# A change to a kernel

A Trainium2 kernel in Tile for eight cores. Each change is traced through the code before it is run; then its result is given, and at the end why.

## The inputs

From the reference program:

~~~python
D_MODEL = 1024
BATCH = 1
SEQ = 512
DEPTH = 2
D_MIX = D_MODEL
D_CONV = D_MIX // 2
CONV_WIDTH = 31
CONV_PAD = CONV_WIDTH // 2
HEAD_DIM = 64
N_Q_HEADS = (D_MIX - D_CONV) // HEAD_DIM
N_KV_HEADS = 2
GQA_GROUP = N_Q_HEADS // N_KV_HEADS
D_ATTN = N_Q_HEADS * HEAD_DIM
D_KV = N_KV_HEADS * HEAD_DIM
D_IN = 2 * D_CONV + D_ATTN + 2 * D_KV
WINDOW = 128
BLOCK = 128
D_FF = 2816
EPS = 1e-6
kernel_name = "hybrid_conformer_conv_swa_alibi_macaron"
_drawn_inputs = setup_float32
def setup_float32(seed: int = 0) -> dict:
    key = jax.random.key(0)
    ks = jax.random.split(key, 24)
    f32 = jnp.float32
    def nrm(k, shape, scale):
        return jax.random.normal(k, shape, f32) * scale
    def gain(k, shape):
        return 1.0 + 0.02 * jax.random.normal(k, shape, f32)
    return {
        "x": jax.random.normal(ks[0], (BATCH, SEQ, D_MODEL), f32),
        "ffn1_norm": gain(ks[1], (DEPTH, D_MODEL)),
        "ffn1_w_gate": nrm(ks[2], (DEPTH, D_MODEL, D_FF), D_MODEL ** -0.5),
        "ffn1_w_up": nrm(ks[3], (DEPTH, D_MODEL, D_FF), D_MODEL ** -0.5),
        "ffn1_w_down": nrm(ks[4], (DEPTH, D_FF, D_MODEL), D_FF ** -0.5),
        "mix_norm": gain(ks[5], (DEPTH, D_MODEL)),
        "w_in": nrm(ks[6], (DEPTH, D_MODEL, D_IN), D_MODEL ** -0.5),
        "conv_w": nrm(ks[7], (DEPTH, CONV_WIDTH, D_CONV), CONV_WIDTH ** -0.5),
        "conv_b": nrm(ks[8], (DEPTH, D_CONV), 0.01),
        "conv_ln_g": gain(ks[9], (DEPTH, D_CONV)),
        "conv_ln_b": nrm(ks[10], (DEPTH, D_CONV), 0.01),
        "attn_sink": nrm(ks[11], (DEPTH, N_Q_HEADS), 0.5),
        "out_norm_conv": gain(ks[12], (DEPTH, D_CONV)),
        "out_norm_attn": gain(ks[13], (DEPTH, D_ATTN)),
        "w_out": nrm(ks[14], (DEPTH, D_MIX, D_MODEL), D_MIX ** -0.5),
        "ffn2_norm": gain(ks[15], (DEPTH, D_MODEL)),
        "ffn2_w_gate": nrm(ks[16], (DEPTH, D_MODEL, D_FF), D_MODEL ** -0.5),
        "ffn2_w_up": nrm(ks[17], (DEPTH, D_MODEL, D_FF), D_MODEL ** -0.5),
        "ffn2_w_down": nrm(ks[18], (DEPTH, D_FF, D_MODEL), D_FF ** -0.5),
        "final_norm": gain(ks[19], (D_MODEL,)),
    }
def setup_float32(seed=0):
    import zlib
    import numpy as np
    out = dict(_drawn_inputs(seed))
    spreads = {}
    factors = {'ffn1_norm': 4.496,
     'conv_b': 3.895,
     'conv_ln_g': 12.707,
     'conv_ln_b': 27.69,
     'out_norm_conv': 18.704,
     'out_norm_attn': 16.702,
     'ffn2_norm': 7.03,
     'final_norm': 8.002}
    for name, (base, spread) in spreads.items():
        noise = np.random.default_rng([zlib.crc32(name.encode()), seed]).standard_normal(out[name].shape)
        drawn = base * np.exp(spread * noise) if base else spread * noise
        out[name] = __import__('jax').numpy.asarray(drawn.astype(out[name].dtype))
    for name, factor in factors.items():
        out[name] = (out[name] * factor).astype(out[name].dtype)
    return out
def setup_inputs():
    return {k: jnp.asarray(v).astype(jnp.bfloat16) for k, v in setup_float32(0).items()}
~~~

## The kernel

This version passes the check below. Parts that the changes do not touch are left out, as marked.

~~~python
import concourse.bass as bass
from concourse import mybir
BF = mybir.dt.bfloat16
F32 = mybir.dt.float32
I32 = mybir.dt.int32
ALU = mybir.AluOpType
ACTF = mybir.ActivationFunctionType
AX = mybir.AxisListType
D = 1024
SEQ = 512
NL = 2
C = 128
NC = 4
# ... lines 14 to 29 left out
        "conv_ln_g": (None, ALL),
        "conv_ln_b": (None, ALL),
        "attn_sink": (None, ALL),
        "out_norm_conv": (None, ALL),
        "out_norm_attn": (None, ALL),
        "w_out": (None, None, ALL),
    }
class Event:
    def __init__(self):
        self.t = None
class Plan:
# ... lines 41 to 60 stand in the diff
    def start(self, item):
        kind, a, b = item[4]
        if kind == "W":
            if a.t is None:
# ... lines 65 to 74 stand in the diff
            best = None
            for item in self.live:
                t = self.start(item)
                if t is None:
                    continue
                key = (t if item[4][0] == "E" else t - 1e-3, item[1], item[2])
                if best is None or key < best[0]:
                    best = (key, item, t)
            assert best is not None, [i[4] for i in self.live]
            t0 = best[2]
            pick = best
            for item in self.live:
                t = self.start(item)
                if t is not None and item[4][0] == "E" and best[1][4][0] == "E" and item[4][1] == best[1][4][1] and t <= t0 + 0.1:
                    key = (item[1], t, item[2])
# ... lines 90 to 108 stand in the diff
    return ("E", "V", 0.065 + cols * k)
def AC(cols):
    return ("E", "A", 0.09 + cols * 0.00084)
def wait(ev):
# ... lines 113 to 119 stand in the diff
        "sq": 512, "xsf": 512}
class Kernel:
    def __init__(self, tc, ins, outs, pool, work, psum):
        self.tc, self.nc, self.ins, self.out = tc, tc.nc, ins, outs[0]
        self.pool, self.work, self.psum = pool, work, psum
# ... lines 125 to 136 stand in the diff
        name, tag = tag, ALIAS.get(tag, tag)
        size = 2 if dt == BF else 4
        n = 1
        for d in shape[1:]:
            n *= d
        full = SIZE.get(tag)
        if full is None:
            full = 1024 if n >= 128 and dt == F32 and shape[1] != 384 else n * size
        t = self.work.tile([128, full // size], dt, name=name, tag=tag, bufs=bufs or BUFS.get(tag, 2))
        t = t[:shape[0], 0:n]
        if len(shape) == 3:
            t = t.rearrange("p (a b) -> p a b", a=shape[1])
# ... lines 149 to 169 stand in the diff
        if len(shape) == 3:
            t = t.rearrange("p (a b) -> p a b", a=shape[1])
        self.held.append((t, key))
        return t
    def drop(self, t):
# ... lines 175 to 186 stand in the diff
        self.sem_i += 1
# ... lines 188 to 194 stand in the diff
        i = self.nc.sync.dma_start(out=out, in_=in_)
        if len(self.loads) >= self.lag:
            self.tc.add_manual_dep(i.ins, self.loads[-self.lag].ins.name, mybir.DependencyInfo(mybir.DependencyClass.Sync, mybir.DependencyReason.DATA), reason="pace")
        self.loads.append(i)
    def load_ffn(self, l, n, first=False):
        nc, ins = self.nc, self.ins
        if n == 1 and l == 1:
            wg, wu, wd = self.w10
        elif n == 2 and l == 1:
            wg, wu, wd = self.w21
        else:
# ... lines 206 to 212 left out
        parts = []
        for q in range(2):
            s = slice(q * 4, q * 4 + 4)
            parts.append((wg[:, s, :], g[:, s, :]))
            parts.append((wu[:, s, :], u[:, s, :]))
        parts.append((wd[:, 0:1, :], d[0:128].rearrange("(k p) f -> p k f", p=128)))
        parts.append((wd[:, 1:2, :], d[128:256].rearrange("(k p) f -> p k f", p=128)))
        parts.append((wd[0:96, 2, :], d[256:352]))
        if first:
            return (wg, wu, wd), parts
        for o, i in parts:
            self.load(o, i)
        return wg, wu, wd
    def load_mix(self, l):
        nc, ins, pid = self.nc, self.ins, self.pid
        if l == 0:
            win = self.P([128, 8, 320], BF, f"win_{l}")
            wo = self.P([128, 8, 128], BF, f"wo_{l}")
        else:
            win, wo = self.wm[0]
# ... lines 233 to 238 left out
        self.load(wo[0:64], v[0])
        self.load(wo[64:128], v[1])
        return win, wo
    def setup(self):
        nc, ins, pid = self.nc, self.ins, self.pid
# ... lines 244 to 285 left out
        self.h2 = self.P([128, 544], BF, "h2")
        nc.vector.memset(self.h2[:], 0.0)
# ... lines 288 to 307 left out
        nc, ins, pid = self.nc, self.ins, self.pid
        par = self.par
        for i, (src, lo, n) in enumerate(((ins["mix_norm"], 0, 128), (ins["ffn2_norm"], 0, 128),
                                          (ins["ffn1_norm"][:, bass.ds(pid * 128, 128)], 0, 128), (ins["conv_b"], 0, 64),
                                          (ins["conv_ln_g"], 0, 64), (ins["conv_ln_b"], 0, 64),
                                          (ins["out_norm_conv"], 0, 64), (ins["out_norm_attn"], 64, 64))):
            nc.sync.dma_start(out=par[2 * i:2 * i + 2, lo:lo + n], in_=src[:, :])
        nc.sync.dma_start(out=self.cw[:, :, 0, :], in_=ins["conv_w"][:, 0:16].rearrange("l i c -> i l c"))
        nc.sync.dma_start(out=self.cw[0:15, :, 1, :], in_=ins["conv_w"][:, 16:31].rearrange("l i c -> i l c"))
        self.skb = self.P([128, 2], BF, "skb")
        nc.sync.dma_start(out=self.skb[:], in_=ins["attn_sink"].rearrange("l o -> (o l)").partition_broadcast(128))
        self.gfin = self.P([128, D], BF, "gfin")
    def setup2(self):
# ... lines 321 to 328 stand in the diff
        nc.vector.tensor_copy(pars[:], p)
        yield DV(4)
        nc.vector.tensor_scalar(pars[:, 8:12], pars[:, 8:12], 0.5, None, ALU.mult)
        self.drop(p)
        self.g_mix, self.g_f2, self.g_f1, self.cb, self.lng, self.lnb, self.onc, self.ona = [pars[:, 2 * i:2 * i + 2] for i in range(8)]
        self.sink = self.P([128, 2], F32, "sink")
# ... lines 335 to 342 stand in the diff
            yield DV(16)
            nc.vector.tensor_scalar(wt[:], pt, 0.5, None, ALU.mult)
            self.drop(pt)
            cd = self.P([128, 16, 64], BF, f"cd{l}")
            yield ("E", "P", 1.9)
            nc.gpsimd.tensor_tensor(cd[:], self.stack[:].unsqueeze(1).to_broadcast([128, 16, 64]),
                                    wt[:].unsqueeze(2).to_broadcast([128, 16, 64]), ALU.mult)
            self.cd.append(cd)
    def newton(self, v, n, tag, out):
        nc = self.nc
# ... lines 353 to 370 left out
        out.append(y)
    def rms_col(self, x, slot, n, tag, out):
        v = self.W([128, n], F32, f"{tag}v{n}")
        yield DV(n)
        self.nc.vector.tensor_copy(v, x)
        self.drop(slot)
        yield from self.newton(v, n, tag, out)
    def bcast(self, out, y, n=128):
        self.nc.tensor.matmul(out, y.to_broadcast([128, n]), self.ident16[:], start=True, stop=True)
    def rms(self, st, g, ev, out):
        nc = self.nc
# ... lines 382 to 390 stand in the diff
        yield from self.rms_col(p, p, k, "rm", y)
        yield from self.rowcast(y[0], k, out)
# ... lines 393 to 401 stand in the diff
        yield AC(k * C)
        self.nc.scalar.copy(rb, b)
        self.drop(b)
        out[0] = rb
        out[1] = y
    def rms_task(self, st, g, ev, prio):
        out = [None, None, Event()]
        def gen():
            yield from self.rms(st, g, ev, out)
            out[2].t = self.plan.now
        self.plan.spawn(gen(), prio)
        return out
    def start_loads(self):
        nc, ins, pid = self.nc, self.ins, self.pid
        x = ins["x"][0]
        g8 = self.P([8, 128], BF, "g8")
        w, parts = self.load_ffn(0, 1, first=True)
        wg, wu, wd = self.w21
        self.spare = wu[:].rearrange("p a b -> p (a b)")
        xt = [wd[:, 0, :], wd[:, 1, :], wd[:, 2, :], wg[:].rearrange("p a b -> p (a b)")[:, 0:D]]
        def lx(t, eng):
            eng.dma_start(out=xt[t], in_=x[t * 128:(t + 1) * 128])
        def lp(i, eng):
            eng.dma_start(out=parts[i][0], in_=parts[i][1])
# ... lines 426 to 431 left out
        lp(3, nc.scalar)
        lx(2, nc.sync)
        lp(4, nc.sync)
        lp(5, nc.sync)
        lp(6, nc.sync)
        lx(3, nc.sync)
        xo = self.spare[:, 2304:2816].rearrange("p (t f) -> p t f", t=NC)
        nc.sync.dma_start(out=xo, in_=x[:, bass.ds(pid * 128, 128)].rearrange("(t p) f -> p t f", p=128))
        return xt, g8, xo, w
    def start_x(self, t, xt, ev):
# ... lines 442 to 450 stand in the diff
            nc.vector.tensor_copy(self.g8c[:], p)
            self.drop(p)
            self.ss = self.P([128, NC], F32, "ss")
# ... lines 454 to 468 stand in the diff
        self.nc.vector.tensor_scalar(v, self.ss[:, t0:t0 + k], 1.0 / D, EPS, ALU.mult, ALU.add)
        y = []
        yield from self.newton(v, k, "rm", y)
        yield from self.rowcast(y[0], k, out)
    def pr(self, bufs, g):
        t0, n = g
        return bufs[t0 // 256][:, :, t0 % 256:t0 % 256 + n]
    def evict(self, p, hT, m, M, n, rb, ev, left, done):
        nc = self.nc
        yield wait(ev)
        gs = self.W([128, 2, n], F32, "gsc")
# ... lines 480 to 486 stand in the diff
        q = self.W([128, n], F32, "guq")
        yield DV(n)
        nc.vector.tensor_mul(q[:M], gs[:M, 0, :], gs[:M, 1, :])
        yield DV(n)
        nc.vector.scalar_tensor_tensor(hT[:M, m, :], th[:M], 1.0, q[:M], ALU.add, ALU.mult)
        left.append(m)
        if len(left) == 3:
            done.t = self.plan.now
    def ffn(self, w, xgs, g, ready, rout, pe, k_outer, prio, arrive, last):
        nc = self.nc
        wg, wu, wd = w
        n = g[1]
        yield wait(ready)
        yield wait(pe)
        xg = self.pr(xgs, g)
        hT = self.W([128, 3, n], BF, "hT")
        left, done = [], Event()
# ... lines 504 to 511 stand in the diff
                    for j, ww in enumerate((wg, wu)):
                        nc.tensor.matmul(ps[m][:M, j, :], ww[:, k, o:o + M], xg[:, k, :], start=k == 0 and j == 0, stop=k == 7,
                                         skip_group_check=True)
            for m, (o, M) in enumerate(MT):
# ... lines 516 to 523 stand in the diff
                        nc.tensor.matmul(p[:M, j, :], ww[:, k, o:o + M], xg[:, k, :], start=k == 0, stop=k == 7)
                self.plan.spawn(self.evict(p, hT, m, M, n, rout, rout[2], left, done), prio)
        pe2 = self.pe_turn()
        yield wait(done)
        if last:
            yield from self.last_down(wd, hT, g, arrive)
            return
        per = 512 // n
        pb = self.W([128, 8, n], BF, "pbx")
        state = []
        out = Event()
        def ev(oo, p):
            if oo % 2 == 0 or n == 256:
                yield AC(512)
                nc.scalar.copy(pb[:, per * oo:per * oo + per, :], p[:])
            else:
                yield DV(256)
# ... lines 541 to 553 stand in the diff
                for m, (_, M) in enumerate(MT):
                    nc.tensor.matmul(p[:, i, :], wd[:M, m, o * 128:(o + 1) * 128], hT[:M, m, :], start=m == 0, stop=m == 2)
            self.plan.spawn(ev(oo, p), prio)
        yield wait(out)
        yield from self.send(self.pr(self.R, g), pb, 0.73 * n / 128, arrive, rearrange="R p S f -> S p R f")
    def pe_turn(self):
        self.turn.t = self.plan.now
    def reduce(self, g, ev):
        nc = self.nc
        t0, n = g
        yield wait(ev)
        R, x = self.pr(self.R, g), self.x[:, t0:t0 + n]
# ... lines 566 to 568 left out
        t2 = self.W([128, 2, n], F32, "t2")
        yield DV(2 * n)
        nc.vector.tensor_add(t2, t1[:, 0:2, :], t1[:, 2:4, :])
        yield DV(n)
        nc.vector.tensor_add(t2[:, 0, :], t2[:, 0, :], t2[:, 1, :])
        yield DV(n)
        nc.vector.scalar_tensor_tensor(x, t2[:, 0, :], 0.25, x, ALU.mult, ALU.add)
    def gather(self, g, gain, l, xgs, st, ev, evs, prio):
        nc = self.nc
        t0, n = g
        x = self.x[:, t0:t0 + n]
        sq = self.W([128, n], BF, "sq")
        xs = self.W([128, n], BF, "xsend")
# ... lines 582 to 590 stand in the diff
            nc.scalar.copy(sr, p)
            self.drop(p)
            yield from self.send(st[0:8, t0:t0 + n], sr, 0.03, evs, repeat="R p f -> S (R p) f")
        yield AC(n)
        nc.scalar.activation(xs, x, ACTF.Copy, scale=gain[:, l:l + 1])
        self.plan.spawn(stat(), prio)
        yield from self.send(self.pr(xgs, g), xs, 0.73 * n / 128, ev, repeat="R p f -> S p R f")
    def win(self, l, g, ev, rout, done, prio):
        nc = self.nc
        t0, n = g
        k2 = n // C
# ... lines 602 to 616 stand in the diff
        yield wait(rout[2])
        rb, y = rout[0], rout[1]
        gt = self.W([64, n], F32, "gt")
        yield DV(n)
        nc.vector.tensor_mul(gt, p[64:128, 0, :], rb[64:128])
        ar = self.W([64, n], F32, "ar")
        yield DV(n)
        nc.vector.tensor_mul(ar, p[0:64, 0, :], rb[0:64])
        yield AC(n)
        nc.scalar.activation(gt, gt, ACTF.Tanh, scale=0.5)
        yield DV(n)
        nc.vector.scalar_tensor_tensor(self.qT[:, sl], p[0:64, 1, :], 0.125, rb[0:64], ALU.mult, ALU.mult)
        yield DV(n)
# ... lines 630 to 636 stand in the diff
        for i in range(k2):
            yield AC(64)
            nc.scalar.activation(self.v[:, t0 // C + i, :], v[:, i, :], ACTF.Copy, scale=y[:, i:i + 1])
        self.drop(v)
        done.t = self.plan.now
    def conv(self, l, g, ev, arrive):
# ... lines 643 to 664 stand in the diff
        nc.tensor.matmul(s[:, 1, :], self.onesf[0:64], sq, start=True, stop=True)
# ... lines 666 to 672 stand in the diff
        nc = self.nc
        lo, hi = max(b - 1, 0), min(b + 2, NC)
# ... lines 675 to 682 stand in the diff
        mx = self.W([128, 1], F32, "mx")
        yield DV(n)
        nc.vector.tensor_reduce(mx, s[:, :n], AX.X, ALU.max)
        nm = self.W([128, 1], F32, "nm")
        sk = self.sink[:, l:l + 1]
        yield DV(60)
        nc.vector.tensor_scalar(nm, mx, sk, -1.0, ALU.max, ALU.mult)
        pe = self.W([128, 384], BF, "pe")
# ... lines 691 to 697 stand in the diff
        dn = self.W([128, 1], F32, "dn")
        yield DV(60)
        nc.vector.tensor_scalar(dn, sm, es, 16.0, ALU.add, ALU.mult)
        rc = self.W([128, 1], F32, "rc")
        yield DV(1)
        nc.vector.reciprocal(rc, dn)
# ... lines 704 to 721 stand in the diff
        nc.scalar.activation(yt[64:128, off:off + C], po[64:128], ACTF.Copy, scale=self.ona[64:128, l:l + 1])
        yield AC(C)
        nc.scalar.activation(ysq[64:128, off:off + C], po[64:128], ACTF.Square)
        self.drop(po)
        done.t = self.plan.now
    def conv2(self, l, g, yt, ysq, ev, attn_done, arrY, arrS, prio):
        nc = self.nc
        t0, n = g
# ... lines 730 to 738 stand in the diff
        m = self.W([128, 2, k], F32, f"lnm{k}")
        yield DV(2)
        nc.vector.tensor_copy(m, q)
        self.drop(q)
        nv = self.W([128, k], F32, f"lnnv{k}")
        if k == 1:
            yield DV(60)
            nc.vector.scalar_tensor_tensor(nv, m[:, 0, :], m[:, 0, :], m[:, 1, :], ALU.mult, ALU.subtract)
        else:
            m2 = self.W([128, k], F32, "lnm2")
            yield DV(2)
            nc.vector.tensor_mul(m2, m[:, 0, :], m[:, 0, :])
            yield DV(2)
            nc.vector.tensor_sub(nv, m2, m[:, 1, :])
        ve = self.W([128, k], F32, f"lnve{k}")
        yield DV(1)
        nc.vector.tensor_scalar(ve, nv, -1.0, EPS, ALU.mult, ALU.max)
        out = []
        yield from self.newton(ve, k, "ln", out)
        y = out[0]
        my = self.W([128, k], F32, f"lnmy{k}")
# ... lines 760 to 767 stand in the diff
        for i in range(k):
            self.bcast(pr[:, 1, i * C:(i + 1) * C], my[:, i:i + 1], 64)
        z1 = self.W([64, n], F32, "z1")
        yield DV(n)
# ... lines 772 to 778 stand in the diff
        zz = self.W([64, n], F32, "zz")
        yield DV(n)
        nc.vector.tensor_scalar(zz, z1, self.lng[0:64, l:l + 1], self.lnb[0:64, l:l + 1], ALU.mult, ALU.add)
        yield DV(n)
        nc.vector.scalar_tensor_tensor(th, th, 1.0, zz, ALU.add, ALU.mult)
        for a in attn_done:
            yield wait(a)
# ... lines 786 to 794 stand in the diff
            nc.scalar.copy(sr, s)
            self.drop(s)
            yield from self.send(self.yst[0:16, t0:t0 + n], sr, 0.03, arrS, repeat="R p f -> S (R p) f")
        self.plan.spawn(stat(), prio)
        yield DV(n)
        nc.vector.tensor_scalar(yt[0:64, :], th, self.onc[0:64, l:l + 1], None, ALU.mult)
        yield from self.send(self.pr(self.Y, g), yt, 0.73 * n / 128, arrY, repeat="R p f -> S p R f")
    def wout(self, l, g, arrY, arrS, ev, evs, prio, last):
        nc = self.nc
        t0, n = g
        k = n // C
        wo, Y, st = self.wm[l][1], self.pr(self.Y, g), self.yst
        rr = self.W([128, 2, n], F32, "rr")
# ... lines 808 to 825 stand in the diff
                nc.scalar.copy(rr[:, a, :], b)
                self.drop(b)
# ... lines 828 to 850 stand in the diff
        yield DV(n)
        nc.vector.tensor_add(x, x, t2)
        if last:
            self.plan.spawn(self.last_x(g), prio + 5)
        yield from self.gather(g, self.g_f2, l, self.xgB, self.stB, ev, evs, prio)
    def last_down(self, wd, hT, g, arrive):
        nc = self.nc
        c = g[0] // C
# ... lines 859 to 878 stand in the diff
        k = n // C
        xs = self.W([128, 8, k, 16], BF, "xsf")
        yield AC(n)
        self.nc.scalar.copy(xs, self.x[:, t0:t0 + n].rearrange("p (k s q) -> p s k q", k=k, s=8))
        yield from self.send(self.Xr[:, :, t0 // C:t0 // C + k, :], xs, 0.1 * k, None, rearrange="R p S k q -> S p R k q")
# ... lines 884 to 892 stand in the diff
            yield PE(8 * MM)
            for r in range(4):
                nc.tensor.matmul(pf[f][:, r * 128:(r + 1) * 128], self.Xr[:, 4 * f + r, c, :], self.ident4[:],
                                 start=r == 0, stop=False, skip_group_check=True)
            nc.tensor.matmul(pf[f][:], self.sel16[:], self.Rf[c][:, f * 512:(f + 1) * 512], start=False, stop=True,
                             skip_group_check=True)
            yield AC(512)
            nc.scalar.activation(junk, pf[f][:], ACTF.Square, scale=0.25, accum_out=ss[:, f:f + 1])
        s1 = self.W([128, 1], F32, "s1f")
        yield DV(60)
# ... lines 903 to 911 left out
        for it, cc in enumerate((-3.0, -12.0)):
            t = self.W([16, 1], F32, f"ft{it}")
            yield DV(60)
            nc.vector.scalar_tensor_tensor(t, y, x, y, ALU.mult, ALU.mult)
            z = self.W([16, 1], F32, f"fz{it}")
            yield DV(1)
            nc.vector.scalar_tensor_tensor(z, t, cc, y, ALU.add, ALU.mult)
            y = z
        of = self.W([16, D], BF, "of")
        for f in range(2):
# ... lines 922 to 928 stand in the diff
        nc, tc = self.nc, self.tc
        self.pid = nc.partition_id()
        self.kv = self.pid // 4
        self.lag = 2
        two = range(2)
        self.xgA = [self.P([128, 8, 256], BF, f"xgA{c}") for c in two]
        self.xgB = [self.P([128, 8, 256], BF, f"xgB{c}") for c in two]
        self.xgC = [self.P([128, 8, 256], BF, f"xgC{c}") for c in two]
        self.R = [self.P([128, 8, 256], BF, f"R{c}") for c in two]
        self.Y = [self.P([128, 8, 256], BF, f"Y{c}") for c in two]
# ... lines 939 to 942 left out
        self.Xr = self.P([128, 8, NC, 16], BF, "Xr")
        self.Rf = [self.R[c // 2][:, (c % 2) * 4:(c % 2) * 4 + 4, :].rearrange("p a b -> p (a b)") for c in range(NC)]
        self.O = [self.xgC[c // 2][:, (c % 2) * 4:(c % 2) * 4 + 4, :].rearrange("p a b -> p (a b)") for c in range(NC)]
        self.qT = self.P([64, SEQ], BF, "qT")
        self.kT = self.P([64, SEQ], BF, "kT")
        self.v = self.P([128, NC, 64], BF, "v")
# ... lines 949 to 951 left out
        xt, self.g8, xo, w10 = self.start_loads()
        self.setup()
        self.load_params()
        shared = [t[:] for t in (*self.xgA, *self.xgB, *self.xgC, *self.R, *self.Y, self.yst, self.lnst, self.stA, self.stB,
                                 self.Xr)]
        with tc.collective(replica_groups=[list(range(8))], shared_outs=shared, sems=90) as cc:
# ... lines 958 to 962 left out
            with tc.manual_schedule(engines={ET.PE, ET.Activation, ET.DVE, ET.Pool}):
                self.flow(xt, xo, w1, w2)
    def flow(self, xt, xo, w1, w2):
        plan = self.plan
        G = {"01": (0, 256), "0": (0, 128), "1": (128, 128), "2": (256, 128), "3": (384, 128), "23": (256, 256)}
        E = {}
        def ev(name):
            return E.setdefault(name, Event())
        def startup():
            for t in range(NC):
                e = Event()
                e.t = (3.6, 4.4, 9.2, 12.2)[t]
                yield from self.start_x(t, xt, e)
                if t == 1:
# ... lines 977 to 979 left out
                    ev("x1_0_01").t = max(plan.now, 7.5)
                if t > 1:
                    out = [None, None, ev(f"r1_0_{t}")]
                    E[f"rout1_0_{t}"] = out
                    plan.spawn(chain(self.start_r(t, 1, out), out), 1)
                    ev(f"x1_0_{t}").t = plan.now
            self.wm[0] = self.load_mix(0)
            w2[0] = self.load_ffn(0, 2)
            plan.spawn(later(), 8)
        def later():
            e = Event()
# ... lines 991 to 999 stand in the diff
            yield DV(512)
            self.nc.vector.tensor_copy(self.x[:], p.rearrange("p a b -> p (a b)"))
            self.drop(p)
            ev("setup").t = plan.now
        def chain(gen, out):
            yield from gen
            out[2].t = plan.now
        def ffn_seq(l, n, groups):
            for i, s in enumerate(groups):
                g = G[s]
                key = f"{n}_{l}_{s}"
                last = n == 2 and l == NL - 1
                first = n == 1 and l == 0
                if not first:
                    E["rout" + key] = self.rms_task(self.stA if n == 1 else self.stB, g, ev("st" + key), 2)
# ... lines 1015 to 1019 left out
                yield from wrapped_ffn(w, n, l, s, key, g, last, first and i == 0, prio)
        def wrapped_ffn(w, n, l, s, key, g, last, ko, prio):
            ready = ev("x" + key)
# ... lines 1023 to 1027 left out
            def body():
                yield from self.ffn(w, self.xgC if n == 1 else self.xgB, g, ready, E["rout" + key], z, ko, prio, ev("A" + key), last)
                if n == 1 and s == "3" and l == 0:
                    w1[1] = self.load_ffn(1, 1)
                ev("F" + key).t = plan.now
            plan.spawn(body(), prio)
            yield wait(nxt)
        def rg(l, n, s):
            g = G[s]
            key = f"{n}_{l}_{s}"
            yield wait(ev("setup"))
            yield from self.reduce(g, ev("A" + key))
            if n == 1:
                yield from self.gather(g, self.g_mix, l, self.xgA, self.stA, ev(f"xm_{l}_{s}"), ev(f"stm_{l}_{s}"), 3)
            else:
                nk = {"0": "0", "1": "1", "23": "23"}[s]
                yield from self.gather(g, self.g_f1, 1, self.xgC, self.stA, ev(f"x1h_{nk}"), ev(f"st1h_{nk}"), 3)
        def both(a, b, c):
            yield wait(a)
            yield wait(b)
            c.t = plan.now
        def mix(l):
# ... lines 1050 to 1056 left out
            for s, src, p in (("0", "01", 3), ("1", "2", 4), ("23", "3", 5)):
# ... lines 1058 to 1060 left out
                for b, i in bl:
                    d = Event()
                    done.append(d)
                    plan.spawn(self.attn(l, b, yt[s], ysq[s], i * C, ev(f"h_{l}_{src}"), d), p)
                plan.spawn(self.conv2(l, G[s], yt[s], ysq[s], ev(f"ln_{l}_{s}"), done, ev(f"Y_{l}_{s}"), ev(f"ys_{l}_{s}"), p), p)
                plan.spawn(self.wout(l, G[s], ev(f"Y_{l}_{s}"), ev(f"ys_{l}_{s}"), ev(f"xw_{l}_{s}"), ev(f"stw_{l}_{s}"), p, last), p)
        def main():
            for l in range(NL):
# ... lines 1069 to 1081 left out
                yield from seq
# ... lines 1083 to 1091 left out
                yield from ffn_seq(l, 2, g2)
# ... lines 1093 to 1097 left out
        def scale_gain():
            e = Event()
            e.t = plan.now + 20.0
# ... lines 1101 to 1109 left out
def kernel(tc, ins, outs):
    with (
        tc.sbuf_pool(name="keep", bufs=1) as pool,
        tc.sbuf_pool(name="work", bufs=2) as work,
        tc.psum_pool(name="psum", bufs=2) as psum,
    ):
        Kernel(tc, ins, outs, pool, work, psum).run()
~~~

## The check

Each version is built for the chip and then run in the instruction-level simulator with its race detector on. The run must end, and the outputs must be finite and agree with the reference within bounds. A version can fail by a data race, a semaphore race, a deadlock, NaN or inf, wrong values, a read of memory that it has not written, or a refusal by the build. The simulator fills memory that was never written with NaN and refuses most reads of bytes that still belong to an earlier tile. Tile gives a tile its slot at its first write; tiles of one tag take their slots in the order in which the code first writes them, while other ready work may be reordered; a deadlock over slots is found when the kernel is built. The race detector takes semaphore waits and drains, with what follows from them, as order. Queue order serves between TensorE's matmuls and transposes, except in the row-tile case below; on another engine it does not order a compute instruction's write after an earlier compute instruction's read, whatever the distance. It also counts as data races, when nothing orders them, two engines on one PSUM bank and 32-partition quadrant, reads included; two matmuls from different row tiles of one tiling mode into one bank and quadrant; and two Pool instructions in which different Q7 cores both read or both write the same 16 partitions, the cores being counted from each operand's start partition. A wait on an engine's compute instruction covers its earlier compute instructions. Most reads of SBUF or PSUM bytes last written under another tensor's name are refused, padding included.

## Change 1, to the kernel above

~~~diff
--- before.py
+++ after.py
@@ -41,20 +41,51 @@
     def __init__(self):
         self.free = {}
         self.dma = 0.0
-        self.res = {}
+        self.clock = 0.0
+        self.units = [True] * 15
+        self.tiny = list(range(16))
         self.live = []
         self.now = 0.0
         self.seq = 0
+    def find(self, k):
+        if k == 0:
+            return self.tiny[0] if self.tiny else None
+        if k == 1:
+            best = None
+            for i in range(15):
+                if self.units[i]:
+                    if i == 14 or not self.units[i ^ 1]:
+                        return i
+                    if best is None:
+                        best = i
+            return best
+        for i in range(0, 14, 2):
+            if self.units[i] and self.units[i + 1]:
+                return i
+        return None
+    def grab(self, k):
+        i = self.find(k)
+        if k == 0:
+            self.tiny.remove(i)
+        for j in range(k):
+            self.units[i + j] = False
+        return (k, i)
+    def give(self, key):
+        k, i = key
+        if k == 0:
+            self.tiny.append(i)
+        for j in range(k):
+            self.units[i + j] = True
     def spawn(self, gen, prio, t=None):
         self.seq += 1
         item = [self.now if t is None else t, prio, self.seq, gen, None, None]
         self.live.append(item)
         self.step(item)
-    def step(self, item):
+    def step(self, item, value=None):
         keep = self.now
         self.now = item[0]
         try:
-            item[4] = next(item[3])
+            item[4] = item[3].send(value)
         except StopIteration:
             self.live.remove(item)
         self.now = keep
@@ -65,10 +96,13 @@
                 return None
             return max(item[0], a.t)
         if kind == "A":
-            if self.res[a] == 0:
+            if self.find(a) is None:
                 return None
-            return item[0]
-        lag = 0.0 if item[5] == a and a != "V" or item[5] is None else 0.13
+            return max(item[0], self.clock)
+        if item[5] is None or item[5] == a and a != "V":
+            lag = 0.0
+        else:
+            lag = 0.27 if a == "PE" else (0.2 if item[5] == "PE" else 0.13)
         return max(item[0] + lag, self.free.get(a, 0.0))
     def run(self):
         while self.live:
@@ -90,19 +124,22 @@
                     if key < (pick[1][1], pick[2], pick[1][2]):
                         pick = (None, item, t)
             item, t = pick[1], pick[2]
+            value = None
             kind, a, b = item[4]
             if kind == "E":
                 self.free[a] = t + b
                 item[0] = t + b
                 item[5] = a
             elif kind == "A":
-                self.res[a] -= 1
+                value = self.grab(a)
                 item[0] = t
+                item[5] = None
             else:
                 item[0] = t
                 if kind == "W":
                     item[5] = None
-            self.step(item)
+            self.clock = max(self.clock, t - 1.0)
+            self.step(item, value)
 def PE(us):
     return ("E", "PE", us)
 def DV(cols, k=0.00104):
@@ -113,7 +150,7 @@
     return ("W", ev, None)
 def take(res):
     return ("A", res, None)
-MM = 0.062
+MM = 0.068
 BUFS = {"hT": 3, "rb": 4, "gsc": 3, "fth": 3, "guq": 3, "cv": 3, "mx": 3, "pbx": 2}
 ALIAS = {"srow": "row", "lnrow": "row", "ssr": "row", "sq0": "of", "junk": "of"}
 SIZE = {"row": 2048, "of": 2048, "pbx": 4096, "hT": 1536, "gsc": 2048, "rr": 2048, "t1": 2048, "t2": 2048, "xsend": 512,
@@ -125,12 +162,8 @@
         self.sem_i = 0
         self.loads = []
         self.held = []
-        self.slots = {"t": list(range(16)), "s": list(range(5))}
-        self.tiny = [psum.tile([128, 512], F32, name="tiny", tag="tiny", bufs=1)]
-        self.mid = [psum.tile([128, 512], F32, name=f"mid{i}", tag=f"mid{i}", bufs=1) for i in range(2)]
-        self.mid.append(self.tiny[0][:, 256:512])
+        self.banks = [psum.tile([128, 512], F32, name=f"bank{i}", tag=f"bank{i}", bufs=1) for i in range(8)]
         self.plan = Plan()
-        self.plan.res = {"gu": 3, "d": 2, "t": 16, "s": 5}
     def P(self, shape, dt, name):
         return self.pool.tile(shape, dt, name=name)
     def W(self, shape, dt, tag, bufs=None):
@@ -149,21 +182,17 @@
         elif len(shape) == 4:
             t = t.rearrange("p (a b c) -> p a b c", a=shape[1], b=shape[2])
         return t
-    def ps(self, shape, dt, tag):
-        if tag != "s":
-            return self.psum.tile(shape, dt, name="ps_" + tag, tag=tag, bufs={"gu": 3, "d": 2}[tag])
+    def pget(self, shape, dt):
         n = 1
         for d in shape[1:]:
             n *= d
         size = n * (2 if dt == BF else 4)
-        if size <= 32:
-            i = self.slots["t"].pop(0)
-            t = self.tiny[0][:, i * 16:i * 16 + size // 4 + (size % 4 > 0)]
-            key = ("t", i)
+        key = yield ("A", 0 if size <= 32 else (1 if size <= 1024 else 2), None)
+        units, at = key
+        if units == 0:
+            t = self.banks[7][:, 256 + at * 16:256 + at * 16 + (size + 3) // 4]
         else:
-            i = self.slots["s"].pop(0)
-            t = self.mid[i // 2][:, (i % 2) * 256:(i % 2) * 256 + size // 4]
-            key = ("s", i)
+            t = self.banks[at // 2][:, (at % 2) * 256:(at % 2) * 256 + size // 4]
         t = t[:shape[0]]
         if dt == BF:
             t = t.bitcast(BF)
@@ -175,12 +204,9 @@
         for i, (o, key) in enumerate(self.held):
             if o is t:
                 del self.held[i]
-                self.slots[key[0]].append(key[1])
-                self.plan.res[key[0]] += 1
+                self.plan.give(key)
                 return
         raise KeyError
-    def rel(self, res):
-        self.plan.res[res] += 1
     def send(self, out_ap, in_ap, dur, ev=None, **kw):
         yield ("E", "P", 0.05)
         s = self.cc.sems[self.sem_i]
@@ -188,7 +214,7 @@
         inc = self.cc.remote_dma_broadcast_einops(out_ap, in_ap, remote_sem=s, **kw)
         self.cc.wait_inc(s, inc, acquire=[out_ap])
         p = self.plan
-        p.dma = max(p.dma, p.now + 0.35) + dur
+        p.dma = max(p.dma, p.now + 0.5) + dur
         if ev is not None:
             ev.t = p.dma + 0.3
     def load(self, out, in_):
@@ -321,8 +347,7 @@
         nc = self.nc
         self.cd = []
         pars = self.P([128, 16], F32, "pars")
-        yield take("t")
-        p = self.ps([128, 16], BF, "s")
+        p = (yield from self.pget([128, 16], BF))
         yield PE(0.1)
         nc.tensor.transpose(p, self.par[:], self.ident[0:16, 0:16])
         yield DV(16)
@@ -335,8 +360,7 @@
         yield DV(2)
         nc.vector.tensor_copy(self.sink[:], self.skb[:])
         for l in range(NL):
-            yield take("t")
-            pt = self.ps([128, 16], BF, "s")
+            pt = (yield from self.pget([128, 16], BF))
             yield PE(0.1)
             nc.tensor.transpose(pt, self.cw[:, l].rearrange("i a c -> i (a c)"), self.ident[0:16, 0:16])
             wt = self.P([128, 16], F32, f"cwt{l}")
@@ -382,9 +406,8 @@
         t0, n = g
         k = n // C
         yield wait(ev)
-        yield take("t")
         yield PE(0.15 * k)
-        p = self.ps([128, k], F32, "s")
+        p = (yield from self.pget([128, k], F32))
         for i in range(k):
             nc.tensor.matmul(p[:, i:i + 1], st[:, t0 + i * C:t0 + (i + 1) * C], self.onesd[:], start=True, stop=True)
         y = []
@@ -393,9 +416,8 @@
         out.append(y[0])
         out[2].t = self.plan.now
     def rowcast(self, y, k, out):
-        yield take("s")
         yield PE(0.25 * k)
-        b = self.ps([128, k * C], F32, "s")
+        b = (yield from self.pget([128, k * C], F32))
         for i in range(k):
             self.bcast(b[:, i * C:(i + 1) * C], y[:, i:i + 1])
         rb = self.W([128, k * C], F32, "rb")
@@ -442,9 +464,8 @@
         nc = self.nc
         yield wait(ev)
         if t == 0:
-            yield take("t")
             yield PE(0.1)
-            p = self.ps([128, 8], BF, "s")
+            p = (yield from self.pget([128, 8], BF))
             nc.tensor.transpose(p, self.g8[:], self.ident[0:8, 0:8])
             self.g8c = self.P([128, 8], F32, "g8c")
             yield DV(8)
@@ -454,15 +475,14 @@
         sq = self.W([128, D], BF, "sq0", 2)
         yield AC(1024)
         nc.scalar.activation(sq, xt[t], ACTF.Square, accum_out=self.ss[:, t:t + 1])
-        yield take("d")
         yield PE(0.8)
-        p = self.ps([128, 8, 128], BF, "d")
+        p = (yield from self.pget([128, 8, 128], BF))
         for k in range(8):
             nc.tensor.transpose(p[:, k, :], xt[t][:, k * 128:(k + 1) * 128], self.ident[:])
         yield DV(1024)
         nc.vector.tensor_tensor(self.xgC[t // 2][:, :, (t % 2) * C:(t % 2) * C + C], p[:],
                                 self.g8c[:].unsqueeze(2).to_broadcast([128, 8, 128]), ALU.mult)
-        self.rel("d")
+        self.drop(p)
     def start_r(self, t0, k, out):
         v = self.W([128, k], F32, f"ss1{k}", 2)
         yield DV(k)
@@ -480,7 +500,7 @@
         yield DV(2 * n)
         rb = rb[0]
         nc.vector.tensor_tensor(gs[:M], p[:M], rb[:M].unsqueeze(1).to_broadcast([M, 2, n]), ALU.mult)
-        self.rel("gu")
+        self.drop(p)
         th = self.W([128, n], F32, "fth")
         yield AC(n)
         nc.scalar.activation(th[:M], gs[:M, 0, :], ACTF.Tanh, scale=0.5)
@@ -504,8 +524,7 @@
         if k_outer:
             ps = []
             for _ in MT:
-                yield take("gu")
-                ps.append(self.ps([128, 2, n], F32, "gu"))
+                ps.append((yield from self.pget([128, 2, n], F32)))
             for k in range(8):
                 yield PE(6 * MM * n / 128)
                 for m, (o, M) in enumerate(MT):
@@ -516,8 +535,7 @@
                 self.plan.spawn(self.evict(ps[m], hT, m, M, n, rout, rout[2], left, done), prio)
         else:
             for m, (o, M) in enumerate(MT):
-                yield take("gu")
-                p = self.ps([128, 2, n], F32, "gu")
+                p = (yield from self.pget([128, 2, n], F32))
                 for j, ww in enumerate((wg, wu)):
                     yield PE(8 * MM * n / 128)
                     for k in range(8):
@@ -541,13 +559,12 @@
                 nc.vector.tensor_copy(pb[:, 4:6, :], p[:, 0:2])
                 yield AC(256)
                 nc.scalar.copy(pb[:, 6:8, :], p[:, 2:4])
-            self.rel("d")
+            self.drop(p)
             state.append(oo)
             if len(state) == 8 // per:
                 out.t = self.plan.now
         for oo in range(8 // per):
-            yield take("d")
-            p = self.ps([128, per, n], F32, "d")
+            p = (yield from self.pget([128, per, n], F32))
             for i in range(per):
                 o = per * oo + i
                 yield PE(3 * MM * n / 128)
@@ -582,9 +599,8 @@
         def stat():
             yield AC(n)
             nc.scalar.activation(sq, x, ACTF.Square)
-            yield take("s")
             yield PE(MM * n / 128 + 0.05)
-            p = self.ps([1, n], F32, "s")
+            p = (yield from self.pget([1, n], F32))
             nc.tensor.matmul(p, self.ones[:], sq, start=True, stop=True)
             sr = self.W([1, n], F32, "srow")
             yield AC(n)
@@ -602,15 +618,13 @@
         yield wait(ev)
         win, xg = self.wm[l][0], self.pr(self.xgA, g)
         sl = slice(t0, t0 + n)
-        yield take("gu")
-        p = self.ps([128, 2, n], F32, "gu")
+        p = (yield from self.pget([128, 2, n], F32))
         for j in range(2):
             yield PE(8 * MM * n / 128)
             for k in range(8):
                 nc.tensor.matmul(p[:, j, :], win[:, k, j * 128:(j + 1) * 128], xg[:, k, :], start=k == 0, stop=k == 7)
-        yield take("s")
         yield PE(8 * 0.033 * k2)
-        v = self.ps([128, k2, 64], F32, "s")
+        v = (yield from self.pget([128, k2, 64], F32))
         for i in range(k2):
             for k in range(8):
                 nc.tensor.matmul(v[:, i, :], xg[:, k, i * C:(i + 1) * C], win[:, k, 256:320], start=k == 0, stop=k == 7)
@@ -630,7 +644,7 @@
         nc.vector.scalar_tensor_tensor(self.h2[0:64, 15 + t0:15 + t0 + n], gt, 1.0, ar, ALU.add, ALU.mult)
         yield DV(n)
         nc.vector.tensor_mul(self.kT[:, sl], p[64:128, 1, :], rb[64:128])
-        self.rel("gu")
+        self.drop(p)
         yield AC(n)
         z = 1 if t0 == 0 else 0
         nc.scalar.copy(self.h2[64:128, t0 - 1 + z:t0 - 1 + n], self.h2[0:64, 15 + t0 + z:15 + t0 + n])
@@ -643,22 +657,19 @@
         nc = self.nc
         t0, n = g
         yield wait(ev)
-        yield take("gu")
-        p = self.ps([64, n], F32, "gu")
+        p = (yield from self.pget([64, n], F32))
         cd = self.cd[l]
-        for i0 in (0, 8):
-            yield PE(8 * MM * n / 128)
-            for i in range(i0, i0 + 8):
-                nc.tensor.matmul(p[:], cd[:, i, :], self.h2[:, i + t0:i + t0 + n], start=i == 0, stop=i == 15)
+        yield PE(16 * MM * n / 128)
+        for i in range(16):
+            nc.tensor.matmul(p[:], cd[:, i, :], self.h2[:, i + t0:i + t0 + n], start=i == 0, stop=i == 15)
         cv = self.W([64, n], F32, "cv")
         yield AC(n)
         nc.scalar.activation(cv, p[:], ACTF.Identity, bias=self.cb[0:64, l:l + 1])
         sq = self.W([64, n], F32, "csq")
         yield AC(n)
         nc.scalar.activation(sq, p[:], ACTF.Square, bias=self.cb[0:64, l:l + 1])
-        self.rel("gu")
-        yield take("d")
-        s = self.ps([1, 2, n], F32, "d")
+        self.drop(p)
+        s = (yield from self.pget([1, 2, n], F32))
         yield PE(0.25 * n / 128)
         nc.tensor.matmul(s[:, 0, :], self.onesf[0:64], cv, start=True, stop=True)
         yield PE(0.25 * n / 128)
@@ -666,7 +677,7 @@
         sr = self.W([1, 2, n], F32, "lnrow")
         yield AC(2 * n)
         nc.scalar.copy(sr, s[:])
-        self.rel("d")
+        self.drop(s)
         self.cv[t0] = cv
         yield from self.send(self.lnst[0:8, :, t0:t0 + n], sr, 0.05, arrive, repeat="R p a f -> S (R p) a f")
     def attn(self, l, b, yt, ysq, off, ev, done):
@@ -675,8 +686,7 @@
         n = (hi - lo) * C
         bo = (lo - (b - 1)) * C
         yield wait(ev)
-        yield take("d")
-        s = self.ps([128, 384], F32, "d")
+        s = (yield from self.pget([128, 384], F32))
         yield PE(2 * MM * n / 128)
         nc.tensor.matmul(s[:, :n], self.ident[:], self.bias[:, bo:bo + n], start=True, stop=False)
         nc.tensor.matmul(s[:, :n], self.qT[:, b * C:(b + 1) * C], self.kT[:, lo * C:hi * C], start=False, stop=True)
@@ -691,7 +701,7 @@
         sm = self.W([128, 1], F32, "sm")
         yield AC(n + 60)
         nc.scalar.activation(pe[:, :n], s[:, :n], ACTF.Exp, bias=nm, accum_out=sm)
-        self.rel("d")
+        self.drop(s)
         es = self.W([128, 1], F32, "es")
         yield AC(60)
         nc.scalar.activation(es, sk, ACTF.Exp, bias=nm)
@@ -704,18 +714,16 @@
         pn = self.W([128, 384], BF, "pn")
         yield DV(n, 0.0004)
         nc.vector.tensor_scalar(pn[:, :n], pe[:, :n], rc, None, ALU.mult)
-        yield take("s")
         yield PE(MM * n / 128)
-        pt = self.ps([128, 3, C], BF, "s")
+        pt = (yield from self.pget([128, 3, C], BF))
         for i in range(hi - lo):
             nc.tensor.transpose(pt[:, i, :], pn[:, i * C:(i + 1) * C], self.ident[:])
         pT = self.W([128, 3, C], BF, "pT")
         yield AC(n)
         nc.scalar.copy(pT[:, :hi - lo, :], pt[:, :hi - lo, :])
         self.drop(pt)
-        yield take("s")
         yield PE(MM * n / 128)
-        po = self.ps([128, C], F32, "s")
+        po = (yield from self.pget([128, C], F32))
         for i in range(hi - lo):
             nc.tensor.matmul(po[64:128], self.v[:, lo + i, :], pT[:, i, :], start=i == 0, stop=i == hi - lo - 1)
         yield AC(C)
@@ -730,9 +738,8 @@
         k = n // C
         st = self.lnst
         yield wait(ev)
-        yield take("t")
         yield PE(0.2 * k)
-        q = self.ps([128, 2, k], F32, "s")
+        q = (yield from self.pget([128, 2, k], F32))
         for a in range(2):
             for i in range(k):
                 nc.tensor.matmul(q[:, a, i:i + 1], st[:, a, t0 + i * C:t0 + (i + 1) * C], self.onesh[:], start=True, stop=True)
@@ -760,8 +767,7 @@
         yield DV(1)
         nc.vector.tensor_mul(my, m[:, 0, :], y)
         cv = self.cv[t0]
-        yield take("d")
-        pr = self.ps([64, 2, n], F32, "d")
+        pr = (yield from self.pget([64, 2, n], F32))
         yield PE(0.5 * k)
         for i in range(k):
             self.bcast(pr[:, 0, i * C:(i + 1) * C], y[:, i:i + 1], 64)
@@ -772,7 +778,7 @@
         nc.vector.tensor_mul(z1, cv, pr[:, 0, :])
         yield DV(n)
         nc.vector.tensor_sub(z1, z1, pr[:, 1, :])
-        self.rel("d")
+        self.drop(pr)
         th = self.W([64, n], F32, "lth")
         yield AC(n)
         nc.scalar.activation(th, z1, ACTF.Tanh, scale=self.lng[0:64, l:l + 1], bias=self.lnb[0:64, l:l + 1])
@@ -786,9 +792,8 @@
         def stat():
             yield AC(n)
             nc.scalar.activation(ysq[0:64, :], th, ACTF.Square)
-            yield take("s")
             yield PE(MM * n / 128 + 0.05)
-            s = self.ps([2, n], F32, "s")
+            s = (yield from self.pget([2, n], F32))
             nc.tensor.matmul(s, self.sel2b[:], ysq, start=True, stop=True)
             sr = self.W([2, n], F32, "ssr")
             yield AC(n)
@@ -808,18 +813,16 @@
         rdone = Event()
         def scales():
             yield wait(arrS)
-            yield take("t")
             yield PE(0.15 * k)
-            p = self.ps([128, 2, k], F32, "s")
+            p = (yield from self.pget([128, 2, k], F32))
             for i in range(k):
                 nc.tensor.matmul(p[:, :, i], st[:, t0 + i * C:t0 + (i + 1) * C], self.ysel[:], start=True, stop=True)
             y = []
             yield from self.rms_col(p.rearrange("p a k -> p (a k)"), p, 2 * k, "ry", y)
             y = y[0]
             for a in range(2):
-                yield take("s")
                 yield PE(0.25 * k)
-                b = self.ps([128, n], F32, "s")
+                b = (yield from self.pget([128, n], F32))
                 for i in range(k):
                     self.bcast(b[:, i * C:(i + 1) * C], y[:, a * k + i:a * k + i + 1])
                 yield AC(n)
@@ -828,23 +831,20 @@
             rdone.t = self.plan.now
         self.plan.spawn(scales(), prio)
         yield wait(arrY)
-        yield take("gu")
-        po = self.ps([128, 2, n], F32, "gu")
-        yield take("d")
-        pa = self.ps([128, n], F32, "d")
+        pw = (yield from self.pget([128, 2, n], F32))
+        po, pa = pw[:, 0, :], pw[:, 1, :]
         yield PE(12 * MM * n / 128)
         for r in range(8):
-            nc.tensor.matmul(po[:, 0, :], wo[0:64, r, :], Y[0:64, r, :], start=r == 0, stop=r == 7)
-            nc.tensor.matmul(pa[:], wo[64:128, r, :], Y[64:128, r, :], start=r == 0, stop=r == 7)
+            nc.tensor.matmul(po, wo[0:64, r, :], Y[0:64, r, :], start=r == 0, stop=r == 7, skip_group_check=True)
+            nc.tensor.matmul(pa, wo[64:128, r, :], Y[64:128, r, :], start=False, stop=r == 7, skip_group_check=True)
         yield wait(rdone)
         t = self.W([128, n], F32, "wo1")
         yield DV(n)
-        nc.vector.tensor_mul(t, po[:, 0, :], rr[:, 0, :])
-        self.rel("gu")
+        nc.vector.tensor_mul(t, po, rr[:, 0, :])
         t2 = self.W([128, n], F32, "wo2")
         yield DV(n)
-        nc.vector.tensor_mul(t2, pa[:], rr[:, 1, :])
-        self.rel("d")
+        nc.vector.tensor_mul(t2, pa, rr[:, 1, :])
+        self.drop(pw)
         x = self.x[:, t0:t0 + n]
         yield DV(n)
         nc.vector.tensor_add(x, x, t)
@@ -859,20 +859,19 @@
         pb = self.W([128, D], BF, "pbx")
         parts = []
         for f in range(2):
-            yield take("d")
-            p = self.ps([128, 512], F32, "d")
+            p = (yield from self.pget([128, 512], F32))
             yield PE(12 * MM)
             for m, (_, M) in enumerate(MT):
                 nc.tensor.matmul(p[:], hT[:M, m, :], wd[:M, m, f * 512:(f + 1) * 512], start=m == 0, stop=m == 2)
             parts.append(p)
         yield AC(512)
         nc.scalar.copy(pb[:, 0:512], parts[0][:])
-        self.rel("d")
+        self.drop(parts[0])
         yield DV(256)
         nc.vector.tensor_copy(pb[:, 512:768], parts[1][:, 0:256])
         yield AC(256)
         nc.scalar.copy(pb[:, 768:1024], parts[1][:, 256:512])
-        self.rel("d")
+        self.drop(parts[1])
         yield from self.send(self.Rf[c], pb, 0.73, arrive, rearrange="R (S p) f -> S (R p) f")
     def last_x(self, g):
         t0, n = g
@@ -884,9 +883,9 @@
     def finish(self, c, ev):
         nc = self.nc
         yield wait(ev)
-        yield take("gu")
-        yield take("gu")
-        pf = [self.ps([16, 512], F32, "gu") for f in range(2)]
+        pf = []
+        for f in range(2):
+            pf.append((yield from self.pget([16, 512], F32)))
         ss = self.W([16, 2], F32, "ssf")
         junk = self.W([16, 512], BF, "junk")
         for f in range(2):
@@ -922,7 +921,7 @@
             fs = slice(f * 512, (f + 1) * 512)
             yield DV(512)
             nc.vector.scalar_tensor_tensor(of[:, fs], pf[f][:], y, self.gfin[0:16, fs], ALU.mult, ALU.mult)
-            self.rel("gu")
+            self.drop(pf[f])
         yield from self.send(self.O[c], of, 0.73, None, repeat="R p f -> S (R p) f")
         nc.sync.dma_start(out=self.out[0, c * C:(c + 1) * C, :], in_=self.O[c])
     def run(self):
@@ -991,9 +990,8 @@
             e.t = 12.0
             yield wait(e)
             yield from self.setup2()
-            yield take("s")
             yield PE(0.3)
-            p = self.ps([128, NC, 128], BF, "s")
+            p = (yield from self.pget([128, NC, 128], BF))
             for t in range(NC):
                 self.nc.tensor.transpose(p[:, t, :], xo[:, t, :], self.ident[:])
             self.x = self.P([128, SEQ], F32, "xres")
~~~

### Trace

1. Hunks in order.
 - Plan: `res` counters are replaced by `units` (15 half-banks) and `tiny` (16 cells); `find/grab/give` are added; `step` sends a value into the generator; the lags change.
 - Constants: `MM` goes from 0.062 to 0.068.
 - PSUM: tags gu, d, tiny and mid become eight one-bank tiles `bank0` to `bank7`; `ps` becomes the generator `pget`; `rel` goes and `drop` calls `give`.
 - `send`: only the estimate `p.dma` changes.
 - setup2, rms, rowcast, start_x, evict, ffn, gather, win, attn, conv2, last_down, finish and the startup transposes use `pget`/`drop`.
 - conv: two PE yields of eight matmuls become one of sixteen.
 - wout: `po` (tag gu) and `pa` (tag d) become two halves of one `pw`; `pa` loses its `start`, and both get `skip_group_check=True`.

2. Allocator. `pget` asks for k = 0 up to 32 bytes, 1 up to 1024, else 2. For k = 1, `find` prefers a unit whose partner is taken. For k = 2 it takes an even pair 0, 2, ..., 12, that is bank 0 to bank 6 whole. Unit 14 gives `self.banks[14 // 2][:, 0:...]`, the lower half of bank 7, and the tiny cells start at fp32 column 256 of bank 7, so cell 15 ends by column 256 + 240 + 8 = 504. Are any bytes given out twice? `grab` clears `units[i + j]` and `give` restores them by the same key, so no. Eight banks of 2 KiB fill the 16 KiB per partition exactly.

3. Passing the value. `item[3].send(None)` starts a fresh generator legally; after an "A" request `value = self.grab(a)` goes in, and `key = yield (...)` receives it through the `yield from` chain. `drop` matches on `o is t`. `pget` returns the object it appended, and `evict`, `finish` and `wout` pass that object (`p`, `pf[f]`, `pw`) and not a slice. This closes.

4. Shapes. `[128, 8, 128]` BF is 2048 bytes; `[128, 2, 256]` F32 is 2048; attention scores of 384 F32 are 1536, so a whole bank; `[128, 4, 128]` BF is 1024, half a bank. `[128, 16]` BF is 32 bytes and fits a tiny cell. No matmul output crosses a bank.

5. Half-banks shared by two owners: can a `start=True` in one half destroy an open sum in the other? It clears the bits of the whole bank on the quadrants it writes, so an accumulation must not be interleaved with another opening in the same bank and quadrant. In `ffn` each `j` runs eight matmuls after one yield. In `conv`, `yield PE(16 * MM * n / 128)` now precedes all sixteen; formerly a task could step between the two eights, and the fused yield removes that. `win` issues each `v` group after one yield. The k_outer sums stay open over many yields, but with n = 256 they own whole banks. Their `start=k == 0 and j == 0` leaves j = 1 overwriting on clear bits. `finish` opens and closes each bank within one yield. No open sum is exposed among these printed lines.

6. Two engines on one shared bank: Activation may read one half while TensorE writes the other. Each bank is a single tile, and for a same-bank pair of two different engines within one tensor Tile draws the order, so halves cost waits but leave no unordered pair there.

7. wout. `pw = (yield from self.pget([128, 2, n], F32))`. For n = 128 it is 1024 bytes, one unit, `po` at columns 0 to 127 and `pa` at 128 to 255 of that half. For n = 256 it is a whole bank, columns 0 to 255 and 256 to 511. In both cases `po` and `pa` lie in the same bank, over all 128 output partitions, hence all four quadrants.

8. Values there. r = 0: `po` with `start=True` clears the bank's bits and overwrites its own columns; `pa` with `start=False` finds its columns clear and overwrites. r = 1 to 7 accumulate on both. With issue order taken as given, the sums would be right, and the idiom of one clearing matmul per bank on disjoint columns is an allowed one.

9. Row tiles there. The stationary operands are `wo[0:64, r, :]` and `wo[64:128, r, :]`, the moving ones `Y[0:64, r, :]` and `Y[64:128, r, :]`. Each contracts 64 rows, starting at partition 0 and at partition 64, so the two matmuls sit in different row tiles of the same 64-row mode. The Trainium skill's PSUM page states that different row tiles may not access one bank at the same time, that software has to order them, and that two such writes into one bank and quadrant raise a collision.

10. Does anything order r = 0 of `po` before r = 0 of `pa`? Between them the code has no yield, no other engine and no wait; the loop emits po0, pa0, po1, pa1, ..., po7, pa7 back to back. Tile gives two TensorE instructions queue order only, and queue order does not serve across row tiles. `skip_group_check=True` silences a check on accumulation groups and orders nothing. In the removed lines `po` was a "gu" tile and `pa` a "d" tile, two live tiles and so two banks, which is what kept the row tiles apart. The merge takes that away: pa0 also depends on po0 having cleared the bits, with nothing holding it back.

11. Is the path always run? `mix` spawns `wout` for "0", "1" and "23" of both layers, so the pair occurs on every schedule, fifteen neighbouring pairs per call.

12. Remaining places. Attention's `self.ident[:]` (128 rows) and `qT` (64 rows) differ in tiling mode, so they are not a pair of row tiles of one mode. The other printed K = 64 or shorter operands (`onesf[0:64]`) start at partition 0. Exhaustion of units: `wout` holds `pw` while waiting on `rdone`, and `scales` needs one tiny cell and one half-bank; `assert best is not None` would stop the build if none came free, but 15 units against these holders give no visible cycle. The full set of live tasks depends on lines left out.

13. Weighing. The allocator, bit clearing and cross-engine sharing close. The row-tile pair in `wout` is certain on every schedule and is first met in layer 0's mix, during the run. A planner stall is only possible and not shown. Forecast: the race detector reports two TensorE writes from row tiles 0 and 64 into one bank and quadrant, a data race.

Verdict before the run: it fails with a data race (chance of passing: 6 in 100).

### Result

The version failed with a data race.

~~~text
concourse.bass_interp.WorkerRaceCondition: Worker process crashed during simulation: 2 (exit code 1), 3 (exit code 1), 4 (exit code 1), 5 (exit code 1), 6 (exit code 1), 7 (exit code 1)
Worker 2 raised bass_rust.PsumBankConflict: PSUM bank conflict (core 1): PE WRITE(bank7_110) and the earlier PE WRITE(bank7_110) both use PSUM bank 7, partitions 0-31, and nothing orders them: the earlier instruction is PE instruction #798 and engine PE is only synchronized with PE instructions through #795. PSUM collision: two Tensor Engine matmuls from different row tiles (stationary operands at SBUF partitions 0 and 64, tiling mode 64x128) write the same PSUM bank quadrant (partitions 0-127 and 0-127) without ordering. The PE array runs different row tiles of one tiling mode concurrently; o [cut]
Prior Instruction I-1068 :  PE Matmult wait:S[DVE_88]>=173 out=[dt.float32@bank7_110_set:[[512, 128], [1, 128]]] in=[dt.bfloat16@Y0_126_set:[[2048, 64], [1, 128]], dt.bfloat16@wo_0_351_set:[[1024, 64], [1, 128]]] start_tensor_calc=True stop_tensor_calc=False tile_size=(64, 128) tile_position=(0, 0) ldweights=False  layer=timed_kernel
Current Instruction I-1069 :  PE Matmult out=[dt.float32@bank7_110_set+128:[[512, 128], [1, 128]]] in=[dt.bfloat16@Y0_126_set+131072:[[2048, 64], [1, 128]], dt.bfloat16@wo_0_351_set+65536:[[1024, 64], [1, 128]]] start_tensor_calc=False stop_tensor_calc=False tile_size=(64, 128) tile_position=(64, 0) ldweights=False  layer=timed_kernel
Prior Instruction Traceback:
File "kernel.py", line 1114, in kernel
Kernel(tc, ins, outs, pool, work, psum).run()
File "kernel.py", line 963, in run
self.flow(xt, xo, w1, w2)
File "kernel.py", line 1107, in flow
plan.run()
File "kernel.py", line 142, in run
~~~

## Trying a fix

Steps 9 to 11 found this fault. PE instruction #798, tile position (0, 0), and the current matmul at (64, 0), offset 128, are `po` and `pa` of r = 0 in bank 7; PE is synchronized only through #795. `pa` needs a bank of its own.

~~~diff
--- before.py
+++ after.py
@@ -832,14 +832,16 @@
         self.plan.spawn(scales(), prio)
         yield wait(arrY)
-        pw = (yield from self.pget([128, 2, n], F32))
-        po, pa = pw[:, 0, :], pw[:, 1, :]
+        pw = (yield from self.pget([128, 512], F32))
+        pa = pw[:, 0:n]
+        po = (yield from self.pget([128, n], F32))
         yield PE(12 * MM * n / 128)
         for r in range(8):
-            nc.tensor.matmul(po, wo[0:64, r, :], Y[0:64, r, :], start=r == 0, stop=r == 7, skip_group_check=True)
-            nc.tensor.matmul(pa, wo[64:128, r, :], Y[64:128, r, :], start=False, stop=r == 7, skip_group_check=True)
+            nc.tensor.matmul(po, wo[0:64, r, :], Y[0:64, r, :], start=r == 0, stop=r == 7)
+            nc.tensor.matmul(pa, wo[64:128, r, :], Y[64:128, r, :], start=r == 0, stop=r == 7)
         yield wait(rdone)
         t = self.W([128, n], F32, "wo1")
         yield DV(n)
         nc.vector.tensor_mul(t, po, rr[:, 0, :])
+        self.drop(po)
         t2 = self.W([128, n], F32, "wo2")
         yield DV(n)
~~~

`pa` now owns a whole bank, so neither its own `po` nor the `po` of another `wout` can share it; later owners follow the Vector read. Each sum opens with its own `start`. One call holds three of 15 units, three calls nine, leaving six for `scales`. Separate takes add hold-and-wait, with no visible cycle. A second fault behind the first, among the half-bank sharers, is the larger risk. Chance of passing: 80 in 100.

The patched version passed the check.

The run confirms that giving `pa` a whole bank cures the fault; it was not run on a chip. `po` is freed right after its product. The patch gives up merging both sums into one `pw` request: a call holds three units, where it held one for n = 128 and two for n = 256. The restored `start` and the removed `skip_group_check` were not tested alone. The printed code shows no other place to mend.

## Why change 1 failed

The deciding rule is on the Trainium skill's PSUM page: different row tiles of one mode may not write one bank and quadrant at the same time, and software has to order them. Disjoint columns do not help. Before the change, the separate "gu" and "d" tiles protected this pair.

A chip would be harmed: the page measured error 1004 at four or more columns, and each matmul here writes 128 or, for group "23", 256.

The trace in hindsight. Steps 9 and 10 decided it, and they hold.

Step 5's "with n = 256 they own whole banks" rests on left-out lines that choose the groups. Step 12's open doubt about planner exhaustion is settled: simulation began, so `plan.run()` had finished and `assert best is not None` did not fire. The other PSUM sharing in steps 5 and 6 is not settled by the failing run, which stopped at this pair; the patched version keeps the same allocator and passed.

To carry over. When a change merges PSUM tiles, check the start partitions of the matmul operands: matmuls from different row tiles of one mode that write the same quadrant need separate banks, or a wait or an explicit drain between them, even with disjoint columns.
